# A change to a kernel

A Trainium2 kernel in Tile. Each change is traced through the code before it is run; then its result is given, and at the end why.

## The inputs

From the reference program:

~~~python
D_MODEL = 1024
BATCH = 1
SEQ = 256
DEPTH = 2
HEAD_DIM = 64
N_MIXERS = 2
DSW_GROUPS = ((128, 1), (512, 4), (2048, 16))
DSW_N_GROUPS = len(DSW_GROUPS)
DSW_HEADS_PER_GROUP = D_MODEL // (2 * HEAD_DIM)
DSW_HEADS = DSW_N_GROUPS * DSW_HEADS_PER_GROUP
DSW_OUT_WIDTH = DSW_HEADS_PER_GROUP * HEAD_DIM
MOBA_HEADS = D_MODEL // HEAD_DIM
MOBA_BLOCK = 256
MOBA_TOPK = 3
MOBA_Q_CHUNK = 32
D_FF = 4 * D_MODEL
REL_BUCKETS = 32
REL_MAX_DISTANCE = 2048
BIAS_HEADS = max(DSW_HEADS, MOBA_HEADS)
N_A_LAYERS = (DEPTH + 1) // 2
N_B_LAYERS = DEPTH // 2
EPS = 1e-6
NEG = -1e30
SCALE = HEAD_DIM ** -0.5
kernel_name = "hybrid_dilated_moba_sqrelu"
_drawn_inputs = setup_inputs
def setup_inputs(seed: int = 0) -> dict:
    key = jax.random.key(seed)
    ks = jax.random.split(key, 16)
    D = D_MODEL
    nrm = lambda k, shape, s: jax.random.normal(k, shape, jnp.float32) * s
    a_qkv_cols = 3 * DSW_HEADS * HEAD_DIM
    b_qkv_cols = 3 * MOBA_HEADS * HEAD_DIM
    return {
        "x": nrm(ks[0], (BATCH, SEQ, D), 1.0),
        "rel_bias": nrm(ks[1], (REL_BUCKETS, BIAS_HEADS), 0.3),
        "norm_mix": 1.0 + nrm(ks[2], (DEPTH, D), 0.02),
        "norm_ffn": 1.0 + nrm(ks[3], (DEPTH, D), 0.02),
        "a_w_qkv": nrm(ks[4], (N_A_LAYERS, D, a_qkv_cols), D ** -0.5),
        "a_q_gain": 1.0 + nrm(ks[5], (N_A_LAYERS, HEAD_DIM), 0.02),
        "a_k_gain": 1.0 + nrm(ks[6], (N_A_LAYERS, HEAD_DIM), 0.02),
        "a_w_o": nrm(ks[7], (N_A_LAYERS, DSW_OUT_WIDTH, D), DSW_OUT_WIDTH ** -0.5),
        "b_w_qkv": nrm(ks[8], (N_B_LAYERS, D, b_qkv_cols), D ** -0.5),
        "b_q_gain": 1.0 + nrm(ks[9], (N_B_LAYERS, HEAD_DIM), 0.02),
        "b_k_gain": 1.0 + nrm(ks[10], (N_B_LAYERS, HEAD_DIM), 0.02),
        "b_w_o": nrm(ks[11], (N_B_LAYERS, MOBA_HEADS * HEAD_DIM, D), (MOBA_HEADS * HEAD_DIM) ** -0.5),
        "ffn_w1": nrm(ks[12], (DEPTH, D, D_FF), D ** -0.5),
        "ffn_w2": nrm(ks[13], (DEPTH, D_FF, D), 0.5 * D_FF ** -0.5),
    }
def setup_inputs(seed=0):
    import zlib
    import numpy as np
    out = dict(_drawn_inputs(seed))
    spreads = {}
    factors = {'norm_mix': 5.769,
     'norm_ffn': 3.67,
     'a_q_gain': 8.0,
     'a_k_gain': 8.0,
     'b_q_gain': 8.0,
     'b_k_gain': 8.0}
    for name, (base, spread) in spreads.items():
        noise = np.random.default_rng([zlib.crc32(name.encode()), seed]).standard_normal(out[name].shape)
        drawn = base * np.exp(spread * noise) if base else spread * noise
        out[name] = __import__('jax').numpy.asarray(drawn.astype(out[name].dtype))
    for name, factor in factors.items():
        out[name] = (out[name] * factor).astype(out[name].dtype)
    return out
~~~

## The kernel

This version passes the check below.

~~~python
import math
from contextlib import ExitStack
import numpy as np
import concourse.bass as bass
import concourse.tile as tile
from concourse import mybir
from concourse.masks import make_identity
from concourse._compat import with_exitstack
F32 = mybir.dt.float32
F32R = mybir.dt.float32r
AF = mybir.ActivationFunctionType
ALU = mybir.AluOpType
AX = mybir.AxisListType
P = 128
S = 256
NT = 2
D = 1024
HD = 64
DFF = 4096
REL_BUCKETS = 32
REL_MAX_DISTANCE = 2048
GROUPS = ((128, 1), (512, 4), (2048, 16))
NG = 3
HG = 8
HB = 16
EPS = 1e-6
NEG = -1e30
NV = 512
RAW = 5
SPLIT = 7
NPT = 10
def _constants():
    dist = 255 - np.arange(NV)
    n = np.maximum(dist, 0)
    half = REL_BUCKETS // 2
    large = half + (np.log(np.maximum(n, 1) / half) / math.log(REL_MAX_DISTANCE / half) * half).astype(np.int64)
    bucket = np.where(n < half, n, np.minimum(large, REL_BUCKETS - 1))
    onehot = (np.arange(REL_BUCKETS)[:, None] == bucket[None, :]).astype(np.float32)
    mask_a = np.zeros((NG * HG, NV), np.float32)
    for g, (window, dil) in enumerate(GROUPS):
        ok = (dist >= 0) & (dist <= window) & (dist % dil == 0)
        mask_a[g * HG:(g + 1) * HG] = np.where(ok, 0.0, NEG)[None, :]
    mask_b = np.broadcast_to(np.where(dist >= 0, 0.0, NEG)[None, :], (HB, NV)).astype(np.float32)
    return onehot, mask_a, mask_b
@with_exitstack
def trunk(ctx, tc, x, rel_bias, norm_mix, norm_ffn, a_w_qkv, a_q_gain, a_k_gain, a_w_o,
          b_w_qkv, b_q_gain, b_k_gain, b_w_o, ffn_w1, ffn_w2, onehot, mask_a, mask_b, out):
    nc = tc.nc
    const = ctx.enter_context(tc.tile_pool(name="const", bufs=1))
    wp = ctx.enter_context(tc.tile_pool(name="wp", bufs=1))
    act = ctx.enter_context(tc.tile_pool(name="act", bufs=1))
    small = ctx.enter_context(tc.tile_pool(name="small", bufs=6))
    dram = ctx.enter_context(tc.tile_pool(name="dram", bufs=1, space=bass.MemoryType.DRAM))
    ps = ctx.enter_context(tc.tile_pool(name="ps", bufs=1, space=bass.MemoryType.PSUM))
    ctx.enter_context(tc.manual_schedule())
    def bank(tag, name):
        return ps.tile([P, 512], F32, tag=tag, bufs=2, name=name)
    def work(tag, bufs, name):
        return act.tile([P, 512], F32, tag=tag, bufs=bufs, name=name)
    units, index = [], {}
    def plan(key, src, rows, gain=None):
        for k in range(rows // 256):
            index[key, k] = len(units)
            units.append((src[k * 256:(k + 1) * 256], None if gain is None else gain + 2 * k))
    order_a = [[(w, g, hf) for w, g in two] for hf in range(2)
               for two in ((("q", 0), ("q", 1)), (("q", 2), ("k", 0)), (("k", 1), ("k", 2)))]
    order_a += [[("v", 0, 0), ("v", 1, 0)], [("v", 2, 0), ("v", 2, 1)], [("v", 0, 1), ("v", 1, 1)]]
    order_b = [[(w, c, 0), (w, c, 1)] for w, c in (("q", 0), ("k", 0), ("q", 1), ("k", 1), ("v", 0), ("v", 1))]
    def plan_qkv(layer, w, order, n, gain):
        for i, ((what, g, hf), (what2, g2, hf2)) in enumerate(order):
            c0 = ("qkv".index(what) * n + g) * 512 + hf * 256
            step = ("qkv".index(what2) * n + g2) * 512 + hf2 * 256 - c0
            src = w[:, c0:c0 + 512] if step == 256 else \
                w[:, c0 - hf * 256:c0 - hf * 256 + 2 * step].rearrange("k (a n) -> k a n", n=step)[:, :, hf * 256:hf * 256 + 256]
            plan((layer, i), src, D, gain)
    def plan_ffn(i):
        def up(j):
            plan(("up", i, j), ffn_w1[i][:, j * 512:(j + 1) * 512], D, 16 + 8 * i)
        up(0)
        for j in range(8):
            if j < 7:
                up(j + 1)
            for n in range(2):
                plan(("down", i, j, n), ffn_w2[i][j * 512:(j + 1) * 512, n * 512:(n + 1) * 512], 512)
    plan_qkv("a", a_w_qkv[0], order_a, NG, 0)
    for n in range(2):
        plan(("wo", "a", n, 0), a_w_o[0][:, n * 512:(n + 1) * 512], 512)
    plan_ffn(0)
    plan_qkv("b", b_w_qkv[0], order_b, 2, 8)
    for hc in range(2):
        for n in range(2):
            plan(("wo", "b", n, hc), b_w_o[0][hc * 512:(hc + 1) * 512, n * 512:(n + 1) * 512], 512)
    plan_ffn(1)
    raw, split = {}, {}
    done = set()
    st = {"dma": 0, "hi": 0, "lo": 0, "asked": 0, "first": 0, "beat": 0, "seq": 0}
    later = []
    def next_dma():
        i = st["dma"]
        if i >= len(units):
            return
        raw[i] = wp.tile([P, 2, 512], F32, tag="raw", bufs=RAW, name=f"raw_{i}")
        src = units[i][0]
        if len(src.shape) == 2:
            src, dst = src.rearrange("(c p) n -> p c n", p=P), raw[i]
        else:
            src, dst = src.rearrange("(c p) a n -> p c a n", p=P), raw[i].rearrange("p c (a n) -> p c a n", a=2)
        if i < 4 or len(src.shape) == 4:
            for c in range(2):
                nc.sync.dma_start(dst[:, c], src[:, c])
        else:
            nc.sync.dma_start(dst, src)
        st["dma"] += 1
    def parts(s):
        i, c = divmod(s, 2)
        return raw[i][:, c, :], split[i][0][:, c, :], split[i][1][:, c, :], units[i][1]
    def next_hi():
        i, c = divmod(st["hi"], 2)
        if i >= len(units) or i >= st["first"] + SPLIT:
            return False
        if c == 0:
            split[i] = (wp.tile([P, 2, 512], F32R, tag="hi", bufs=SPLIT, name=f"hi_{i}"),
                        wp.tile([P, 2, 512], F32R, tag="lo", bufs=SPLIT, name=f"lo_{i}"))
        w, hi, _, gain = parts(st["hi"])
        if gain is None:
            nc.scalar.activation(hi, w, AF.Copy)
        else:
            nc.scalar.activation(hi, w, AF.Copy, scale=gt[:, gain + c:gain + c + 1])
        st["hi"] += 1
        return True
    def next_lo():
        c = st["lo"] % 2
        w, hi, lo, gain = parts(st["lo"])
        if gain is None:
            nc.vector.tensor_sub(lo, w, hi.bitcast(F32))
        else:
            nc.vector.scalar_tensor_tensor(lo, w, gt[:, gain + c:gain + c + 1], hi.bitcast(F32),
                                           op0=ALU.mult, op1=ALU.subtract)
        st["lo"] += 1
        if c == 1:
            next_dma()
    def next_slice():
        more = next_hi()
        if st["lo"] < st["hi"] - (1 if more else 0):
            next_lo()
    def weight(key, k):
        i = index[key, k // 2]
        s = 2 * i + k % 2
        st["asked"] = max(st["asked"], s + 1)
        while st["hi"] <= s:
            assert next_hi(), (key, k)
        while st["lo"] <= s:
            next_lo()
        return split[i][0][:, k % 2, :], split[i][1][:, k % 2, :]
    def used(key, k):
        done.add(index[key, k // 2])
        while st["first"] in done:
            st["first"] += 1
    def defer(beats, fn):
        st["seq"] += 1
        later.append((st["beat"] + beats, st["seq"], fn))
    def beat(n=1):
        for _ in range(n):
            st["beat"] += 1
            while True:
                due = sorted(e for e in later if e[0] <= st["beat"])
                if not due:
                    break
                later.remove(due[0])
                due[0][2]()
            if st["beat"] % 2 == 0 or st["lo"] < st["asked"] + 4:
                next_slice()
    def flush():
        while later:
            e = min(later)
            later.remove(e)
            e[2]()
    def mm3(acc, a, b, first, last):
        nc.tensor.matmul(acc, lhsT=a[0], rhs=b[0], start=first, stop=False)
        nc.tensor.matmul(acc, lhsT=a[0], rhs=b[1], start=False, stop=False)
        nc.tensor.matmul(acc, lhsT=a[1], rhs=b[0], start=False, stop=last)
    h = const.tile([P, NT, D], F32, name="h")
    xv = x[0].rearrange("(p t) d -> p t d", t=NT)
    gst = const.tile([36, P], F32, name="gst")
    nc.scalar.dma_start(gst[0:16, :], norm_mix.rearrange("l (c p) -> (l c) p", p=P))
    nc.sync.dma_start(h[:, 0, 0:512], xv[:, 0, 0:512])
    nc.sync.dma_start(h[:, 1, 0:512], xv[:, 1, 0:512])
    for _ in range(2):
        next_dma()
    nc.sync.dma_start(h[:, :, 512:], xv[:, :, 512:])
    for _ in range(RAW - 2):
        next_dma()
    idle = work("z", 4, "idle")[:, 0:P]
    nc.vector.memset(idle, 0.0)
    warm_ps = bank("o", "warm_ps")
    def keep_warm(n):
        for _ in range(n):
            nc.tensor.matmul(warm_ps[:, 0:P], lhsT=idle, rhs=idle, start=True, stop=True)
    ident = const.tile([P, P], F32, name="ident")
    make_identity(nc, ident)
    rev = const.tile([P, P], F32, name="rev")
    nc.gpsimd.memset(rev, 0.0)
    nc.gpsimd.affine_select(out=rev, in_=rev, compare_op=ALU.not_equal, fill=1.0, base=-(P - 1),
                            pattern=[[1, P]], channel_multiplier=1)
    spread = const.tile([P, S + 1], F32, name="spread")
    nc.gpsimd.memset(spread, 0.0)
    nc.gpsimd.affine_select(out=spread, in_=spread, compare_op=ALU.not_equal, fill=1.0, base=1,
                            pattern=[[-1, S + 1]], channel_multiplier=2)
    mhalf = const.tile([P, 16], F32, name="mhalf")
    nc.gpsimd.memset(mhalf, -0.5)
    warm = const.tile([P, 1], F32, name="warm")
    nc.scalar.activation(warm, ident[:, 0:1], AF.Exp)
    gt = const.tile([P, 36], F32, name="gt")
    gqk = {}
    def gains(r0, r1, name):
        gps = bank("tp", f"gps_{name}")
        nc.tensor.transpose(out=gps[:, r0:r1], in_=gst[r0:r1, :], identity=ident[r0:r1, r0:r1])
        nc.vector.tensor_copy(gt[:, r0:r1], gps[:, r0:r1])
    keep_warm(6)
    gains(0, 16, "mix")
    def other_gains():
        rest = const.tile([20, P], F32, name="rest")
        nc.sync.dma_start(rest[0:16, :], norm_ffn.rearrange("l (c p) -> (l c) p", p=P))
        for i, g in enumerate((a_q_gain, a_k_gain, b_q_gain, b_k_gain)):
            src = bass.AP(tensor=g.tensor, offset=g.offset, ap=[[HD, 1], [0, 2], [1, HD]])
            nc.sync.dma_start(rest[16 + i:17 + i, :].rearrange("o (j d) -> o j d", j=2), src)
        def turned():
            gps = bank("tp", "gps_rest")
            nc.tensor.transpose(out=gps[:, 0:20], in_=rest, identity=ident[0:20, 0:20])
            nc.vector.tensor_copy(gt[:, 16:36], gps[:, 0:20])
            for i, layer in enumerate("ab"):
                gqk[layer] = const.tile([P, 1], F32, name=f"gqk_{layer}")
                nc.vector.scalar_tensor_tensor(gqk[layer], gt[:, 32 + 2 * i:33 + 2 * i], HD ** -0.5,
                                               gt[:, 33 + 2 * i:34 + 2 * i], op0=ALU.mult, op1=ALU.mult)
        defer(6, turned)
    vdram_a = dram.tile([NG * HG, 2, NV // 2], F32, name="vdram_a")
    vdram_b = dram.tile([HB, NV], F32, name="vdram_b")
    def bias_vectors():
        rel = const.tile([REL_BUCKETS, NG * HG], F32, name="rel")
        oh = work("pT", NPT, "oh")[:REL_BUCKETS]
        nc.sync.dma_start(rel, rel_bias)
        nc.sync.dma_start(oh, onehot)
        for layer, n, mask, dst in (("a", NG * HG, mask_a, vdram_a), ("b", HB, mask_b, vdram_b)):
            mv = work("pT", NPT, f"mv_{layer}")
            nc.sync.dma_start(mv[:n], mask)
            def vectors(layer=layer, n=n, dst=dst, mv=mv):
                vps = bank("tp", f"vps_{layer}")
                nc.tensor.matmul(vps[:n], lhsT=rel[:, :n], rhs=oh, start=True, stop=True)
                vec = work("pT", NPT, f"vec_{layer}")
                if layer == "a":
                    nc.vector.tensor_add(vec[:n].rearrange("r (b a) -> r a b", b=2),
                                         vps[:n].rearrange("r (a b) -> r a b", b=2),
                                         mv[:n].rearrange("r (a b) -> r a b", b=2))
                    nc.sync.dma_start(dst.rearrange("r b a -> r (b a)"), vec[:n])
                else:
                    nc.vector.tensor_add(vec[:n], vps[:n], mv[:n])
                    nc.sync.dma_start(dst, vec[:n])
            defer(8 if layer == "a" else 12, vectors)
    def load_bias(layer, p):
        b = act.tile([P, 2, 640], F32, tag="bias", bufs=2, name=f"bias_{layer}_{p}")
        if layer == "a":
            for blk, (g, y, off) in enumerate(((0, 0, 0), (0, 1, 0), (1, 1, 0), (2, 1, 0), (0, 0, 1))):
                src = bass.AP(tensor=vdram_a.tensor, offset=vdram_a.offset + ((g * HG + 2 * p) * 2 + y) * 256 + off,
                              ap=[[1, P], [512, 2], [1, P]])
                nc.sync.dma_start(b[:, :, blk * P:(blk + 1) * P], src)
        else:
            for c0, n, y in ((0, S, 0), (S, P, P)):
                src = bass.AP(tensor=vdram_b.tensor, offset=vdram_b.offset + 2 * p * NV + y,
                              ap=[[1, P], [NV, 2], [1, n]])
                nc.sync.dma_start(b[:, :, c0:c0 + n], src)
        return b
    u = {}
    rstd = {}
    def norm_transpose(which, half, t, natural):
        if t == 0:
            u[half] = tuple(act.tile([P, 4, S], F32R, tag=f"u{half}{s}", bufs=1, name=f"u{s}_{which}_{half}")
                            for s in ("h", "l"))
        tp = bank("tp", f"ut_{which}_{half}_{t}")
        for c in range(4):
            k = 4 * half + c
            nc.tensor.transpose(out=tp[:, c * P:(c + 1) * P], in_=h[:, t, k * P:(k + 1) * P], identity=ident)
        hi, lo = u[half]
        i = tp.rearrange("p (c q) -> p c q", c=4)
        if natural:
            hi, lo = (z.rearrange("p c (q t) -> p t c q", t=NT)[:, t] for z in (hi, lo))
        else:
            hi, lo = (z[:, :, t * P:(t + 1) * P] for z in (hi, lo))
        nc.scalar.activation(hi, i, AF.Copy)
        nc.vector.tensor_sub(lo, i, hi.bitcast(F32))
    def norm_scale(which, natural):
        ss = small.tile([P, NT], F32, tag="ss", name=f"ss_{which}")
        for t in range(NT):
            sq = act.tile([P, D], F32, tag="junk", bufs=1, name=f"sq_{which}_{t}")
            nc.scalar.activation(sq, h[:, t, :], AF.Square, accum_out=ss[:, t:t + 1])
        if natural:
            sp = bank("tp", f"ssn_{which}")
            for t in range(NT):
                for b in range(2):
                    c0 = P * t + 1 - b
                    nc.tensor.matmul(sp[:, t:t + 1], lhsT=spread[:, c0:c0 + P], rhs=ss[:, b:b + 1],
                                     start=b == 0, stop=b == 1)
            ss = sp[:, 0:NT]
        ms = small.tile([P, NT], F32, tag="ms", name=f"ms_{which}")
        nc.vector.tensor_scalar(ms, ss, 1.0 / D, EPS, op0=ALU.mult, op1=ALU.add)
        r = small.tile([P, NT], F32, tag="rstd", name=f"rstd_{which}")
        if which % 2:
            nc.vector.reciprocal(r, ms)
        else:
            nc.gpsimd.tensor_tensor(r, ms, mhalf[:, 0:NT], op=ALU.pow)
        for t in range(NT):
            rstd[t] = r[:, t:t + 1]
    def norm_half(which, half, natural=False, lead=2):
        for t in range(NT):
            defer(lead + t, lambda t=t: norm_transpose(which, half, t, natural))
        if half == 1:
            defer(lead + 4, lambda: norm_scale(which, natural))
    def ux(k, cols):
        hi, lo = u[k // 4]
        return hi[:, k % 4, cols], lo[:, k % 4, cols]
    V, T, oT = {}, {}, {}
    def project(layer, order):
        ng = NG if layer == "a" else 2
        for what in "qk":
            T[what] = act.tile([P, ng, 4, S], F32, tag=f"{what}T", bufs=1, name=f"{what}T_{layer}")
        for g in range(ng):
            V[g] = act.tile([P, NT, 512], F32, tag="v", bufs=3, name=f"v_{layer}{g}")
        for n, pieces in enumerate(order):
            key = (layer, n)
            nm = f"{layer}{n}"
            acc = {}
            passes = [(0, range(4)), (1, range(4)), (0, range(4, 8)), (1, range(4, 8))] if n == 0 else \
                [(0, range(8)), (1, range(8))]
            norms = pieces[0][0] != "v"
            if norms:
                rs = act.tile([P, NT, 8], F32, tag="rs", bufs=3, name=f"rs_{nm}")
            zs = {}
            for t, ks in passes:
                if t not in acc:
                    acc[t] = bank("acc", f"acc_{nm}_{t}")
                for k in ks:
                    mm3(acc[t], ux(k, slice(t * P, (t + 1) * P)), weight(key, k), k == 0, k == 7)
                    if t == 1 and k % 2:
                        used(key, k)
                    beat()
                if ks[-1] != 7:
                    continue
                if not norms:
                    def values(t=t, acc=acc, pieces=pieces):
                        for i, (_, g, hf) in enumerate(pieces):
                            nc.scalar.activation(V[g][:, t, hf * S:(hf + 1) * S], acc[t][:, i * S:(i + 1) * S],
                                                 AF.Copy, scale=rstd[t])
                    defer(1, values)
                    continue
                def raw_heads(t=t, acc=acc, nm=nm, zs=zs, rs=rs):
                    z = zs[t] = work("z", 4, f"z_{nm}_{t}")
                    nc.scalar.activation(z, acc[t], AF.Copy, scale=rstd[t])
                    sq = act.tile([P, D], F32, tag="junk", bufs=1, name=f"hsq_{nm}_{t}")[:, :512]
                    nc.scalar.activation(sq, z, AF.Square)
                    defer(2, lambda: nc.vector.tensor_reduce(
                        rs[:, t, :], sq.rearrange("p (h d) -> p h d", d=HD), op=ALU.add, axis=AX.X))
                defer(1, raw_heads)
            if norms:
                head_norm(layer, pieces, nm, rs, zs)
    def head_norm(layer, pieces, nm, rs, zs):
        box = {}
        def scale():
            nc.vector.tensor_scalar(rs, rs, 1.0 / HD, EPS, op0=ALU.mult, op1=ALU.add)
            r = box["r"] = act.tile([P, NT, 8], F32, tag="r", bufs=3, name=f"r_{nm}")
            nc.gpsimd.tensor_tensor(r, rs, mhalf.rearrange("p (a b) -> p a b", a=NT), op=ALU.pow)
        def normed(t):
            z = zs[t].rearrange("p (h d) -> p h d", d=HD)
            nc.vector.tensor_tensor(z, z, box["r"][:, t, :].unsqueeze(2).to_broadcast([P, 8, HD]), op=ALU.mult)
        def turned(t):
            tp = bank("tp", f"t_{nm}_{t}")
            for i in range(4):
                nc.tensor.transpose(out=tp[:, i * P:(i + 1) * P], in_=zs[t][:, i * P:(i + 1) * P],
                                    identity=rev if pieces[i // 2][0] == "q" else ident)
            def keep():
                for i, (what, g, hf) in enumerate(pieces):
                    o = T[what][:, g, 2 * hf:2 * hf + 2, t * P:(t + 1) * P]
                    p = tp[:, i * S:(i + 1) * S].rearrange("p (a q) -> p a q", a=2)
                    if what == "k":
                        nc.vector.tensor_copy(o, p)
                    else:
                        nc.scalar.activation(o, p, AF.Copy, scale=gqk[layer])
            defer(1, keep)
        defer(4, scale)
        for t in range(NT):
            defer(10 + t, lambda t=t: normed(t))
            defer(12 + t, lambda t=t: turned(t))
    def attend(layer):
        npair = 4 if layer == "a" else 8
        steps = [(p, a, t) for p in range(npair) for a in range(2) for t in range(NT)] if layer == "a" else \
            [(p, a, None) for p in range(npair) for a in range(2)]
        nst = len(steps) // npair
        bias, probs, turned, o, den, ob = {}, {}, {}, {}, {}, {}
        def blocks(a, t):
            if layer == "b":
                return [(1, None, 0), (1, None, 1), (0, None, 0)]
            own = [(t, g, t) for g in range(NG)]
            return own + [(0, 0, 1)] if t == 0 else [(1, 0, 0)] + own
        def logits(n):
            p, a, t = steps[n]
            sp = bank("s", f"s_{layer}_{n}")
            L = work("L", 3, f"L_{layer}_{n}")
            bl = blocks(a, t)
            w = len(bl) * P
            rows = slice(a * HD, (a + 1) * HD)
            for i, (qt, g, kt) in enumerate(bl):
                c, pr = (g, p) if layer == "a" else (p // 4, p % 4)
                nc.tensor.matmul(sp[:, i * P:(i + 1) * P], lhsT=T["q"][rows, c, pr, qt * P:(qt + 1) * P],
                                 rhs=T["k"][rows, c, pr, kt * P:(kt + 1) * P], start=True, stop=True)
            if n % nst == 0:
                den[p] = small.tile([P, NT, 2], F32, tag="den", name=f"den_{layer}_{p}")
                o[p] = bank("o", f"o_{layer}_{p}")
            nmax = small.tile([P, NT], F32, tag="nmax", name=f"nmax_{layer}_{n}")
            off = P if layer == "a" and t == 0 else 0
            rows_of = []
            for qt in range(NT):
                mine = [i for i in range(len(bl)) if bl[i][0] == qt]
                if mine:
                    rows_of.append((qt, L[:, mine[0] * P:(mine[-1] + 1) * P]))
            def biased():
                nc.vector.tensor_add(L[:, :w], sp[:, :w], bias[p][:, a, off:off + w])
                for qt, lv in rows_of:
                    nc.vector.tensor_reduce(nmax[:, qt:qt + 1], lv, op=ALU.max, axis=AX.X, negate=True)
                if n % nst == nst - 1 and p + 2 < npair:
                    bias[p + 2] = load_bias(layer, p + 2)
            def exps():
                for qt, lv in rows_of:
                    nc.scalar.activation(lv, lv, AF.Exp, bias=nmax[:, qt:qt + 1], accum_out=den[p][:, qt, a:a + 1])
            defer(1, biased)
            defer(3, exps)
            probs[n] = L
        def turn(n):
            p, a, t = steps[n]
            w = len(blocks(a, t)) * P
            tp = bank("tp", f"pt_{layer}_{n}")
            for i in range(w // P):
                nc.tensor.transpose(out=tp[:, i * P:(i + 1) * P], in_=probs[n][:, i * P:(i + 1) * P], identity=ident)
            pT = turned[n] = work("pT", NPT, f"pT_{layer}_{n}")
            def keep():
                if layer == "b" and n % 2:
                    nc.vector.tensor_copy(pT[:, :w], tp[:, :w])
                else:
                    nc.scalar.activation(pT[:, :w], tp[:, :w], AF.Copy)
            defer(1, keep)
        def weigh(n):
            p, a, t = steps[n]
            bl = blocks(a, t)
            for i, (qt, g, kt) in enumerate(bl):
                v = V[g if layer == "a" else p // 4]
                col = ((p % 4) * 2 + a) * HD
                nc.tensor.matmul(o[p][:, (qt * 2 + a) * HD:(qt * 2 + a + 1) * HD], lhsT=turned[n][:, i * P:(i + 1) * P],
                                 rhs=v[:, kt, col:col + HD], start=i == 0 or bl[i - 1][0] != qt,
                                 stop=i == len(bl) - 1 or bl[i + 1][0] != qt)
            if n % nst == nst - 1:
                rd = small.tile([P, 4], F32, tag="rd", name=f"rd_{layer}_{p}")
                nc.vector.reciprocal(rd, den[p].rearrange("p t i -> p (t i)"))
                z = ob[p] = act.tile([P, S], F32, tag="ob", bufs=2, name=f"ob_{layer}_{p}")
                nc.vector.tensor_tensor(z.rearrange("p (a d) -> p a d", d=HD),
                                        o[p][:, 0:S].rearrange("p (a d) -> p a d", d=HD),
                                        rd.unsqueeze(2).to_broadcast([P, 4, HD]), op=ALU.mult)
        def finish(p):
            if p % 4 == 0:
                oT[p // 4] = tuple(act.tile([P, 4, S], F32R, tag="ol", bufs=4, name=f"o{s}_{layer}_{p}") for s in "hl")
            tp = bank("tp", f"ot_{layer}_{p}")
            for t in range(NT):
                nc.tensor.transpose(out=tp[:, t * P:(t + 1) * P], in_=ob[p][:, t * P:(t + 1) * P], identity=rev)
            hi, lo = (z[:, p % 4, :] for z in oT[p // 4])
            i = tp[:, 0:S]
            if layer == "b":
                hi, lo = (z.rearrange("p (b t q) -> p t q b", b=2, t=2) for z in (hi, lo))
                i = i.rearrange("p (t q b) -> p t q b", t=2, b=2)
            nc.scalar.activation(hi, i, AF.Copy)
            nc.vector.tensor_sub(lo, i, hi.bitcast(F32))
        def first_bias():
            for p in range(2):
                bias[p] = load_bias(layer, p)
        return first_bias, logits, turn, weigh, finish
    def wo_group(layer, n, acc, hc, ks, nhc):
        for k in ks:
            key = ("wo", layer, n, hc)
            for t in range(NT):
                q = slice(t * P, (t + 1) * P)
                hi, lo = oT[hc]
                mm3(acc[t], (hi[:, k, q], lo[:, k, q]), weight(key, k),
                    hc == 0 and k == 0, hc == nhc - 1 and k == 3)
                if t == 1 and k % 2:
                    used(key, k)
                beat()
    def add_half(n, acc, scale=None):
        for t in range(NT):
            hs = h[:, t, n * 512:(n + 1) * 512]
            if scale is None:
                nc.vector.tensor_add(hs, acc[t], hs)
            else:
                nc.vector.scalar_tensor_tensor(hs, acc[t], scale[t], hs, op0=ALU.mult, op1=ALU.add)
    def ffn(i, after):
        hid, y = {}, {}
        def up(j):
            key = ("up", i, j)
            hh, hl = hid[j] = tuple(act.tile([P, 4, S], F32R, tag="ol", bufs=4, name=f"h{s}_{i}_{j}") for s in "hl")
            first = j == 0
            banks = {}
            def relu2(b, c0, n):
                w = n * S
                r = work("z", 4, f"r_{i}_{j}_{b}")[:, :w]
                defer(1, lambda: nc.scalar.activation(r, banks[b][:, :w], AF.Relu))
                ho, lo = (z[:, c0:c0 + n, :].rearrange("p c q -> p (c q)") for z in (hh, hl))
                defer(3, lambda: nc.vector.tensor_mul(r, r, r))
                defer(5, lambda: nc.scalar.activation(ho, r, AF.Copy))
                defer(7, lambda: nc.vector.tensor_sub(lo, r, ho.bitcast(F32)))
            for c, ks in [(c, r) for r in (range(4), range(4, 8)) for c in range(4)] if first else \
                    [(c, range(8)) for c in range(4)]:
                b, off = (c, 0) if first else (c // 2, c % 2 * S)
                if b not in banks:
                    banks[b] = bank("acc" if b < 2 else "o", f"up_{i}_{j}_{b}")
                o = banks[b][:, off:off + S]
                for k in ks:
                    whi, wlo = weight(key, k)
                    uh, ul = ux(k, slice(0, S))
                    cols = slice(c * P, (c + 1) * P)
                    nc.tensor.matmul(o, lhsT=whi[:, cols], rhs=uh, start=k == 0, stop=False)
                    nc.tensor.matmul(o, lhsT=whi[:, cols], rhs=ul, start=False, stop=False)
                    nc.tensor.matmul(o, lhsT=wlo[:, cols], rhs=uh, start=False, stop=k == 7)
                    if c == 3 and k % 2:
                        used(key, k)
                    if k % 2:
                        beat()
                if ks[-1] == 7 and first:
                    relu2(b, c, 1)
                elif ks[-1] == 7 and c % 2:
                    relu2(b, c - 1, 2)
        def down(j):
            hh, hl = hid[j]
            for n in range(2):
                key = ("down", i, j, n)
                if j == 0:
                    y[n] = [bank("so"[n], f"y_{i}_{n}_{t}") for t in range(NT)]
                for k in range(4):
                    for t in range(NT):
                        q = slice(t * P, (t + 1) * P)
                        mm3(y[n][t], (hh[:, k, q], hl[:, k, q]), weight(key, k), j == 0 and k == 0, j == 7 and k == 3)
                        if t == 1 and k % 2:
                            used(key, k)
                        beat()
                if j == 7:
                    after(n, y[n])
        up(0)
        for j in range(8):
            if j < 7:
                up(j + 1)
            down(j)
    for t in range(NT):
        norm_transpose(0, 0, t, False)
        keep_warm(1)
    keep_warm(2)
    for t in range(NT):
        defer(4 + t, lambda t=t: norm_transpose(0, 1, t, False))
    defer(9, lambda: norm_scale(0, False))
    defer(12, other_gains)
    defer(14, bias_vectors)
    def place(layer, logit_at, turn_at, weigh_at):
        first_bias, logits, turn, weigh, finish = attend(layer)
        nst = 4 if layer == "a" else 2
        defer(30 if layer == "a" else 2, first_bias)
        for n in range(16):
            defer(logit_at(n), lambda n=n: logits(n))
            defer(turn_at(n), lambda n=n: turn(n))
            defer(weigh_at(n), lambda n=n: weigh(n))
            if n % nst == nst - 1:
                defer(weigh_at(n) + 2, lambda n=n: finish(n // nst))
    place("a", lambda n: 64 + 7 * n if n < 8 else 113 + 4 * (n - 8),
          lambda n: 70 + 7 * n if n < 8 else 118 + 4 * (n - 8),
          lambda n: 130 + 2 * n if n < 8 else 146 + 3 * (n - 8) // 4)
    project("a", order_a)
    acc = {0: [bank("acc", f"wo_a_0_{t}") for t in range(NT)]}
    wo_group("a", 0, acc[0], 0, [0, 1], 1)
    acc[1] = [bank("s", f"wo_a_1_{t}") for t in range(NT)]
    wo_group("a", 1, acc[1], 0, [0, 1], 1)
    wo_group("a", 0, acc[0], 0, [2], 1)
    wo_group("a", 0, acc[0], 0, [3], 1)
    add_half(0, acc[0])
    norm_half(1, 0, lead=1)
    wo_group("a", 1, acc[1], 0, [2, 3], 1)
    add_half(1, acc[1])
    norm_half(1, 1)
    def to_second(n, y):
        add_half(n, y, rstd)
        norm_half(2, n, natural=True, lead=3 if n == 0 else 2)
    ffn(0, to_second)
    place("b", lambda n: 48 + 4 * n if n < 8 else 80 + 3 * (n - 8),
          lambda n: 53 + 4 * n if n < 8 else 84 + 3 * (n - 8),
          lambda n: 82 + 2 * n if n < 8 else max(98 + n - 8, 86 + 3 * (n - 8)))
    project("b", order_b)
    acc = {0: [bank("acc", f"wo_b_0_{t}") for t in range(NT)]}
    wo_group("b", 0, acc[0], 0, range(4), 2)
    acc[1] = [bank("s", f"wo_b_1_{t}") for t in range(NT)]
    wo_group("b", 1, acc[1], 0, range(4), 2)
    wo_group("b", 0, acc[0], 1, range(4), 2)
    add_half(0, acc[0])
    norm_half(3, 0, lead=3)
    wo_group("b", 1, acc[1], 1, range(4), 2)
    add_half(1, acc[1])
    norm_half(3, 1)
    ov = out[0].rearrange("(p t) d -> p t d", t=NT)
    def to_out(n, y):
        for t in range(NT):
            hs = h[:, t, n * 512:(n + 1) * 512]
            nc.vector.scalar_tensor_tensor(hs, y[t], rstd[t], hs, op0=ALU.mult, op1=ALU.add)
            nc.sync.dma_start(ov[:, t, n * 512:(n + 1) * 512], hs)
    ffn(1, to_out)
    flush()
_INS = ["x", "rel_bias", "norm_mix", "norm_ffn", "a_w_qkv", "a_q_gain", "a_k_gain", "a_w_o",
        "b_w_qkv", "b_q_gain", "b_k_gain", "b_w_o", "ffn_w1", "ffn_w2"]
def kernel(**inputs):
    import concourse.bacc as _bacc
    from concourse.bass_utils import run_bass_kernel_spmd as _run
    nc = _bacc.Bacc("TRN2", target_bir_lowering=False, num_devices=1)
    arrays, args = {}, []
    def give(name, a):
        a = np.ascontiguousarray(a)
        arrays[f"in_{name}_dram"] = a
        args.append(nc.dram_tensor(f"in_{name}_dram", a.shape, mybir.dt.from_np(a.dtype), kind="ExternalInput").ap())
    for name in _INS:
        give(name, inputs[name])
    for name, a in zip(("onehot", "mask_a", "mask_b"), _constants()):
        give(name, a)
    args.append(nc.dram_tensor("out_0_dram", (1, S, D), F32, kind="ExternalOutput").ap())
    with tile.TileContext(nc) as tc:
        trunk(tc, *args)
    r = _run(nc, [arrays], core_ids=[0])
    return r.results[0]["out_0_dram"]
~~~

## The check

Each version is built for the chip and then run in the instruction-level simulator with its race detector on. The run must end, and the outputs must be finite and agree with the reference within bounds. A version can fail by a data race, a semaphore race, a deadlock, NaN or inf, wrong values, a read of memory that it has not written, or a refusal by the build. The simulator fills memory that was never written with NaN and refuses most reads of bytes that still belong to an earlier tile. Tile gives a tile its slot at its first write; tiles of one tag take their slots in the order in which the code first writes them, while other ready work may be reordered; a deadlock over slots is found when the kernel is built.

## Change 1, to the kernel above

~~~diff
--- before.py
+++ after.py
@@ -190,6 +190,13 @@
     nc.sync.dma_start(h[:, :, 512:], xv[:, :, 512:])
     for _ in range(RAW - 2):
         next_dma()
+    rest = const.tile([20, P], F32, name="rest")
+    nc.sync.dma_start(rest[0:16, :], norm_ffn.rearrange("l (c p) -> (l c) p", p=P))
+    for i, g in enumerate((a_q_gain, a_k_gain, b_q_gain, b_k_gain)):
+        src = bass.AP(tensor=g.tensor, offset=g.offset, ap=[[HD, 1], [0, 2], [1, HD]])
+        nc.sync.dma_start(rest[16 + i:17 + i, :].rearrange("o (j d) -> o j d", j=2), src)
+    rel = const.tile([REL_BUCKETS, NG * HG], F32, name="rel")
+    nc.sync.dma_start(rel, rel_bias)
     idle = work("z", 4, "idle")[:, 0:P]
     nc.vector.memset(idle, 0.0)
     warm_ps = bank("o", "warm_ps")
@@ -219,26 +226,17 @@
     keep_warm(6)
     gains(0, 16, "mix")
     def other_gains():
-        rest = const.tile([20, P], F32, name="rest")
-        nc.sync.dma_start(rest[0:16, :], norm_ffn.rearrange("l (c p) -> (l c) p", p=P))
-        for i, g in enumerate((a_q_gain, a_k_gain, b_q_gain, b_k_gain)):
-            src = bass.AP(tensor=g.tensor, offset=g.offset, ap=[[HD, 1], [0, 2], [1, HD]])
-            nc.sync.dma_start(rest[16 + i:17 + i, :].rearrange("o (j d) -> o j d", j=2), src)
-        def turned():
-            gps = bank("tp", "gps_rest")
-            nc.tensor.transpose(out=gps[:, 0:20], in_=rest, identity=ident[0:20, 0:20])
-            nc.vector.tensor_copy(gt[:, 16:36], gps[:, 0:20])
-            for i, layer in enumerate("ab"):
-                gqk[layer] = const.tile([P, 1], F32, name=f"gqk_{layer}")
-                nc.vector.scalar_tensor_tensor(gqk[layer], gt[:, 32 + 2 * i:33 + 2 * i], HD ** -0.5,
-                                               gt[:, 33 + 2 * i:34 + 2 * i], op0=ALU.mult, op1=ALU.mult)
-        defer(6, turned)
+        gps = bank("tp", "gps_rest")
+        nc.tensor.transpose(out=gps[:, 0:20], in_=rest, identity=ident[0:20, 0:20])
+        nc.vector.tensor_copy(gt[:, 16:36], gps[:, 0:20])
+        for i, layer in enumerate("ab"):
+            gqk[layer] = const.tile([P, 1], F32, name=f"gqk_{layer}")
+            nc.vector.scalar_tensor_tensor(gqk[layer], gt[:, 32 + 2 * i:33 + 2 * i], HD ** -0.5,
+                                           gt[:, 33 + 2 * i:34 + 2 * i], op0=ALU.mult, op1=ALU.mult)
     vdram_a = dram.tile([NG * HG, 2, NV // 2], F32, name="vdram_a")
     vdram_b = dram.tile([HB, NV], F32, name="vdram_b")
     def bias_vectors():
-        rel = const.tile([REL_BUCKETS, NG * HG], F32, name="rel")
         oh = work("pT", NPT, "oh")[:REL_BUCKETS]
-        nc.sync.dma_start(rel, rel_bias)
         nc.sync.dma_start(oh, onehot)
         for layer, n, mask, dst in (("a", NG * HG, mask_a, vdram_a), ("b", HB, mask_b, vdram_b)):
             mv = work("pT", NPT, f"mv_{layer}")
@@ -255,7 +253,7 @@
                 else:
                     nc.vector.tensor_add(vec[:n], vps[:n], mv[:n])
                     nc.sync.dma_start(dst, vec[:n])
-            defer(8 if layer == "a" else 12, vectors)
+            defer(10 if layer == "a" else 14, vectors)
     def load_bias(layer, p):
         b = act.tile([P, 2, 640], F32, tag="bias", bufs=2, name=f"bias_{layer}_{p}")
         if layer == "a":
@@ -287,19 +285,26 @@
             hi, lo = (z[:, :, t * P:(t + 1) * P] for z in (hi, lo))
         nc.scalar.activation(hi, i, AF.Copy)
         nc.vector.tensor_sub(lo, i, hi.bitcast(F32))
+    def norm_squares(which, half):
+        if half == 0:
+            rstd["ss"] = small.tile([P, NT, 2], F32, tag="ss", name=f"ss_{which}")
+        for t in range(NT):
+            sq = act.tile([P, 512], F32, tag="junk", bufs=2, name=f"sq_{which}_{half}_{t}")
+            nc.scalar.activation(sq, h[:, t, half * 512:(half + 1) * 512], AF.Square,
+                                 accum_out=rstd["ss"][:, t, half:half + 1])
     def norm_scale(which, natural):
-        ss = small.tile([P, NT], F32, tag="ss", name=f"ss_{which}")
-        for t in range(NT):
-            sq = act.tile([P, D], F32, tag="junk", bufs=1, name=f"sq_{which}_{t}")
-            nc.scalar.activation(sq, h[:, t, :], AF.Square, accum_out=ss[:, t:t + 1])
+        s2 = rstd["ss"]
         if natural:
             sp = bank("tp", f"ssn_{which}")
             for t in range(NT):
                 for b in range(2):
                     c0 = P * t + 1 - b
-                    nc.tensor.matmul(sp[:, t:t + 1], lhsT=spread[:, c0:c0 + P], rhs=ss[:, b:b + 1],
+                    nc.tensor.matmul(sp[:, 2 * t:2 * t + 2], lhsT=spread[:, c0:c0 + P], rhs=s2[:, b, :],
                                      start=b == 0, stop=b == 1)
-            ss = sp[:, 0:NT]
+            s2 = small.tile([P, NT, 2], F32, tag="ssn", name=f"ssn_{which}_sb")
+            nc.vector.tensor_copy(s2.rearrange("p t i -> p (t i)"), sp[:, 0:4])
+        ss = small.tile([P, NT], F32, tag="sum", name=f"sum_{which}")
+        nc.vector.tensor_add(ss, s2[:, :, 0], s2[:, :, 1])
         ms = small.tile([P, NT], F32, tag="ms", name=f"ms_{which}")
         nc.vector.tensor_scalar(ms, ss, 1.0 / D, EPS, op0=ALU.mult, op1=ALU.add)
         r = small.tile([P, NT], F32, tag="rstd", name=f"rstd_{which}")
@@ -312,8 +317,9 @@
     def norm_half(which, half, natural=False, lead=2):
         for t in range(NT):
             defer(lead + t, lambda t=t: norm_transpose(which, half, t, natural))
+        defer(lead + 3, lambda: norm_squares(which, half))
         if half == 1:
-            defer(lead + 4, lambda: norm_scale(which, natural))
+            defer(lead + 7, lambda: norm_scale(which, natural))
     def ux(k, cols):
         hi, lo = u[k // 4]
         return hi[:, k % 4, cols], lo[:, k % 4, cols]
@@ -354,7 +360,7 @@
                 def raw_heads(t=t, acc=acc, nm=nm, zs=zs, rs=rs):
                     z = zs[t] = work("z", 4, f"z_{nm}_{t}")
                     nc.scalar.activation(z, acc[t], AF.Copy, scale=rstd[t])
-                    sq = act.tile([P, D], F32, tag="junk", bufs=1, name=f"hsq_{nm}_{t}")[:, :512]
+                    sq = act.tile([P, 512], F32, tag="junk", bufs=2, name=f"hsq_{nm}_{t}")
                     nc.scalar.activation(sq, z, AF.Square)
                     defer(2, lambda: nc.vector.tensor_reduce(
                         rs[:, t, :], sq.rearrange("p (h d) -> p h d", d=HD), op=ALU.add, axis=AX.X))
@@ -387,7 +393,7 @@
         defer(4, scale)
         for t in range(NT):
             defer(10 + t, lambda t=t: normed(t))
-            defer(12 + t, lambda t=t: turned(t))
+            defer(13 + t, lambda t=t: turned(t))
     def attend(layer):
         npair = 4 if layer == "a" else 8
         steps = [(p, a, t) for p in range(npair) for a in range(2) for t in range(NT)] if layer == "a" else \
@@ -478,17 +484,17 @@
             for p in range(2):
                 bias[p] = load_bias(layer, p)
         return first_bias, logits, turn, weigh, finish
-    def wo_group(layer, n, acc, hc, ks, nhc):
-        for k in ks:
+    def wo_group(layer, n, acc, hc, ks, nhc, by_tile=False):
+        order = [(k, t) for t in range(NT) for k in ks] if by_tile else [(k, t) for k in ks for t in range(NT)]
+        for k, t in order:
             key = ("wo", layer, n, hc)
-            for t in range(NT):
-                q = slice(t * P, (t + 1) * P)
-                hi, lo = oT[hc]
-                mm3(acc[t], (hi[:, k, q], lo[:, k, q]), weight(key, k),
-                    hc == 0 and k == 0, hc == nhc - 1 and k == 3)
-                if t == 1 and k % 2:
-                    used(key, k)
-                beat()
+            q = slice(t * P, (t + 1) * P)
+            hi, lo = oT[hc]
+            mm3(acc[t], (hi[:, k, q], lo[:, k, q]), weight(key, k),
+                hc == 0 and k == 0, hc == nhc - 1 and k == 3)
+            if t == 1 and k % 2:
+                used(key, k)
+            beat()
     def add_half(n, acc, scale=None):
         for t in range(NT):
             hs = h[:, t, n * 512:(n + 1) * 512]
@@ -538,8 +544,9 @@
                 key = ("down", i, j, n)
                 if j == 0:
                     y[n] = [bank("so"[n], f"y_{i}_{n}_{t}") for t in range(NT)]
-                for k in range(4):
-                    for t in range(NT):
+                tail = i == 1 and j == 7 and n == 1
+                for k, t in [(k, t) for t in range(NT) for k in range(4)] if tail else \
+                        [(k, t) for k in range(4) for t in range(NT)]:
                         q = slice(t * P, (t + 1) * P)
                         mm3(y[n][t], (hh[:, k, q], hl[:, k, q]), weight(key, k), j == 0 and k == 0, j == 7 and k == 3)
                         if t == 1 and k % 2:
@@ -552,15 +559,17 @@
             if j < 7:
                 up(j + 1)
             down(j)
+    norm_squares(0, 0)
     for t in range(NT):
         norm_transpose(0, 0, t, False)
         keep_warm(1)
     keep_warm(2)
     for t in range(NT):
-        defer(4 + t, lambda t=t: norm_transpose(0, 1, t, False))
+        defer(2 + t, lambda t=t: norm_transpose(0, 1, t, False))
+    defer(6, lambda: norm_squares(0, 1))
     defer(9, lambda: norm_scale(0, False))
-    defer(12, other_gains)
-    defer(14, bias_vectors)
+    defer(14, other_gains)
+    defer(16, bias_vectors)
     def place(layer, logit_at, turn_at, weigh_at):
         first_bias, logits, turn, weigh, finish = attend(layer)
         nst = 4 if layer == "a" else 2
@@ -572,11 +581,11 @@
             if n % nst == nst - 1:
                 defer(weigh_at(n) + 2, lambda n=n: finish(n // nst))
     place("a", lambda n: 64 + 7 * n if n < 8 else 113 + 4 * (n - 8),
-          lambda n: 70 + 7 * n if n < 8 else 118 + 4 * (n - 8),
+          lambda n: 70 + 7 * n if n < 8 else 119 + 4 * (n - 8),
           lambda n: 130 + 2 * n if n < 8 else 146 + 3 * (n - 8) // 4)
     project("a", order_a)
     acc = {0: [bank("acc", f"wo_a_0_{t}") for t in range(NT)]}
-    wo_group("a", 0, acc[0], 0, [0, 1], 1)
+    wo_group("a", 0, acc[0], 0, [0, 1], 1, True)
     acc[1] = [bank("s", f"wo_a_1_{t}") for t in range(NT)]
     wo_group("a", 1, acc[1], 0, [0, 1], 1)
     wo_group("a", 0, acc[0], 0, [2], 1)
@@ -595,7 +604,7 @@
           lambda n: 82 + 2 * n if n < 8 else max(98 + n - 8, 86 + 3 * (n - 8)))
     project("b", order_b)
     acc = {0: [bank("acc", f"wo_b_0_{t}") for t in range(NT)]}
-    wo_group("b", 0, acc[0], 0, range(4), 2)
+    wo_group("b", 0, acc[0], 0, range(4), 2, True)
     acc[1] = [bank("s", f"wo_b_1_{t}") for t in range(NT)]
     wo_group("b", 1, acc[1], 0, range(4), 2)
     wo_group("b", 0, acc[0], 1, range(4), 2)
@@ -607,9 +616,12 @@
     ov = out[0].rearrange("(p t) d -> p t d", t=NT)
     def to_out(n, y):
         for t in range(NT):
-            hs = h[:, t, n * 512:(n + 1) * 512]
-            nc.vector.scalar_tensor_tensor(hs, y[t], rstd[t], hs, op0=ALU.mult, op1=ALU.add)
-            nc.sync.dma_start(ov[:, t, n * 512:(n + 1) * 512], hs)
+            for i in range(2 if n == 1 and t == 1 else 1):
+                w = 256 if n == 1 and t == 1 else 512
+                c0 = n * 512 + i * w
+                hs = h[:, t, c0:c0 + w]
+                nc.vector.scalar_tensor_tensor(hs, y[t][:, i * w:(i + 1) * w], rstd[t], hs, op0=ALU.mult, op1=ALU.add)
+                (nc.scalar if i else nc.sync).dma_start(ov[:, t, c0:c0 + w], hs)
     ffn(1, to_out)
     flush()
 _INS = ["x", "rel_bias", "norm_mix", "norm_ffn", "a_w_qkv", "a_q_gain", "a_k_gain", "a_w_o",
~~~

### Trace

1. Hunks in order.
- `rest` and `rel` loads move to the start, on the sync queue.
- `other_gains` transposes and copies at once, with no inner defer.
- `vectors` is deferred 10/14 instead of 8/12.
- New `norm_squares` writes `rstd["ss"]` `[P,2,2]`. Tag `junk` goes from one 4 KiB slot to two 2 KiB slots.
- `norm_scale` uses two-column spread matmuls into `sp[:, 0:4]`, with new tags `ssn` and `sum`.
- `norm_half` runs squares at lead+3 and scale at lead+7.
- `hsq` is now `[P,512]`.
- Head transposes move from 12+t to 13+t.
- `wo_group` gains `by_tile`; `down` gets a `tail` order.
- Startup defers become 2+t, 6, 9, 14 and 16.
- Layer a `turn_at` for n≥8 is 119+4(n-8).
- Two `wo_group` calls pass True.
- `to_out` splits its last piece in two.

2. Early loads. `rest` is written in rows 0:16 by one DMA and rows 16..19 by four more, before `other_gains` at beat 14 transposes all 20 rows. `gt[:, 16:36]` is needed from unit 40 on (9·4 qkv units plus 4 wo units), far later. `gqk["a"]` is read by a `keep` near beat 30. All of it is written earlier in the code.

3. Bias vectors. `bias_vectors` runs at 16, a-vectors at 26, b-vectors at 30. `first_bias` for layer a is deferred 30 from beat 0 and reads only `vdram_a`, whose DMA is traced at 26. The margin shrinks from 8 beats to 4 but the order stands.

4. Norm sums. `s2[:, b, :]` is [128,2] and `sp[:, 2*t:2*t+2]` is [128,2], so shapes agree. Does the start flag for t=1 spoil the t=0 group in the same bank? The Trainium skill's PSUM page says `first_mm` clears bits, not data, and the t=0 group has already ended. `tensor_copy(s2..., sp[:, 0:4])` reads finished values, and the add then reads SBUF twice from the same start partition.

5. Timing of `rstd["ss"]`.
- which=0: half 0 immediately, half 1 at 6, scale at 9; first use of `rstd` is after beat 12.
- which=1: half 0 at lead 1+3=4, exactly the four beats of the following `wo_group`; half 1 at +5.
- which=2: half 0 at +6 within the eight beats of n=1, scale at +9 against a use at +13.
- which=3: half 0 at +6 within eight beats.
Each half is squared after its `add_half`, and the scale comes last.

6. `junk` with two slots. An `hsq` is read by `tensor_reduce` two beats after it is written, and the next one comes at least four beats later. Norm squares have no reader. No circular slot wait arises.

7. SBUF total, small tiles rounded to 32 bytes. wp: 20480+57344 = 77824. act: z 8192, L 6144, pT 20480, bias 10240, u 16384, junk 4096, qT/kT 24576, v 12288, rs/r 384, ob 2048, ol 16384 = 121216. const about 11712. small: 8 tags·6·32 = 1536. The sum is 212288, below about 208 KiB. It fits on this rounding.

8. Later turns in layer a. L_11 is first written at 126 and takes L_8's slot, turned at 119. L_12 at 130 takes L_9's, turned at 123. L_15 at 142 takes L_12's, turned at 135. pT_10 is kept at 128 and takes pT_0's slot, released by `weigh(0)` at 130. Before the change this was 127 against 130, so the gap narrows; the PE work between those beats uses weights split earlier, so no cycle forms. pT_11 at 132 meets `weigh(1)` at 132, which has the lower sequence number. `turn(15)` is at 147, its keep at 148, `weigh(15)` at 146+21//4=151. All ordered.

9. `wo_group("a", 0, acc[0], 0, [0, 1], 1, True)`. Are both k slices of `oT[0]` written before they are read? `place("a")` runs at beat 0. `project("a")` has nine pieces of 16 beats, so it ends at beat 144. `finish(0)` is due at `weigh_at(3)+2` = 138, and it writes `z[:, 0, :]` of the tiles. `finish(1)` is due at `weigh_at(7)+2` = 144+2 = 146, and it alone writes `z[:, 1, :]`.

10. Old order: (k0,t0) traced at 144, (k0,t1) at 145, (k1,t0) after beat 146 has run its callbacks, hence after `finish(1)`. New order `[(k, t) for t in range(NT) for k in ks]` gives (k0,t0) at 144, (k1,t0) at 145, (k0,t1) at 146, (k1,t1) at 147. The second entry reads `hi[:, 1, 0:128]` and `lo[:, 1, 0:128]` while the counter is 145, one beat before `finish(1)`.

11. Can a dependency rescue it? Dependencies follow trace order: the read precedes the write, so `finish(1)`'s write is held behind the read, not the reverse. Nothing flushes `later` early, since `weight` calls only `next_hi` and `next_lo`. These are the first tiles of tag `ol` (`oh_a_0`, `ol_a_0`), so slice 1 has never been written by anyone. Its bytes are the simulator's unwritten fill. The matmul would put NaN into `acc[0][0]`, then into `h`, unless the read itself is refused first.

12. Layer b, same flag. `project("b")` lasts 96 beats from `place`. `finish(0..3)` fall at 86, 90, 94 and 98. t=0 reads k=0..3 at 96, 97, 98 and 99; k=3 is read at 99 after 98. That call is sound.

13. Tail. `down(7)`, n=1 reorders finished hidden tiles, its two weight units stay until `used` at t=1, and per-bank start/stop flags still fall at k=0 of j=0 and k=3 of j=7. `to_out` covers columns 512:1024 of t=1 as 512:768 and 768:1024, with matching `y[t]` slices; the second piece goes from the scalar queue, a legal DMA issuer. Every output element is written once.

14. Weighing. The only fault found is certain on every schedule: tile-major order in layer a reads `oT[0]` slice 1 at beat 145 while its writer is traced at 146. It should show as a read of never-written memory, with NaN spreading from it as the same fault's other face. No race, deadlock or space fault comes earlier.

Verdict before the run: it reads memory that it has not written, or goes out of bounds (chance of passing: 4 in 100).

### Result

The version read memory that it had not written, or went out of bounds.

~~~text
RuntimeError: Attempt to read data for sbuf tensor oh_a_0_1462 (id: 251) accessed memory that's uninitialized
~~~

## Why change 1 failed

Another version passed the same check. Against the failing version:

~~~diff
--- before.py
+++ after.py
@@ -582,7 +582,7 @@
                 defer(weigh_at(n) + 2, lambda n=n: finish(n // nst))
     place("a", lambda n: 64 + 7 * n if n < 8 else 113 + 4 * (n - 8),
           lambda n: 70 + 7 * n if n < 8 else 119 + 4 * (n - 8),
-          lambda n: 130 + 2 * n if n < 8 else 146 + 3 * (n - 8) // 4)
+          lambda n: 130 + 7 * n // 4 if n < 8 else 146 + 3 * (n - 8) // 4)
     project("a", order_a)
     acc = {0: [bank("acc", f"wo_a_0_{t}") for t in range(NT)]}
     wo_group("a", 0, acc[0], 0, [0, 1], 1, True)
~~~

The message names `oh_a_0`, the hi half of `oT[0]`, so a read came before its write. `project("a")` traces 9·16 = 144 beats. Slice 1 of that tile is written only by `finish(1)`, deferred to `weigh_at(7) + 2` = (130 + 14) + 2 = 146. With `by_tile=True` the order is `[(k, t) for t in range(NT) for k in ks]`: (0,0) is traced at beat 144, (1,0) at 145. That second call reads `hi[:, 1, 0:128]` before any code has written it.

The original order placed (0,0) at 144 and (0,1) at 145. The `beat()` after the latter reached 146 and ran `finish(1)` before k=1 was read, which protected it.

The repair, `130 + 7 * n // 4`, gives `weigh_at(7)` = 142 and `finish(1)` at 144, run by the last `beat()` of `project`. The write now precedes both k=1 reads in program order, a real cure. The message gives only the tile; the slice follows from the code, since slice 0 is written by `finish(0)` at 138, before its first read at 144.

The deciding rule is Tile's, not a line of the kernel: dependencies follow the order in which the code issues the accesses, so Tile holds the later write behind the read. On a chip (not run) the matmul would take whatever bytes SBUF held there and add them into `acc[0][0]`, so results would be harmed too.

The trace in hindsight. Steps 9 to 11 decided it: `finish(1)` at 146 against the k=1 read at 145, in `oT[0]`, the very tile the message names. Recounted: the space sum of 212288 bytes against about 208 KiB, the layer b finishes at 86, 90, 94 and 98 with k=3 read at 99, and `weigh(15)` at 151. The pass of the repaired version settles, for the build and simulator, the doubts on `junk`, the two-column spread matmuls, the pT slots, the early loads and the split output. That version keeps all of these, with `weigh_at` alone changed; this moves `weigh(1)` from 132 to 131, so the tie with pT_11 at 132 in step 8 is not in the version that passed. Step 7 assumed a rounding of small tiles to 32 bytes; the pass shows only that the whole fits.

To carry over. When a loop over deferred work is reordered so that a later slice is consumed sooner, recount the beat of each read against the beat at which its producer is due, separately for every call that takes the new order. Here layer b had one beat to spare and layer a was one short.
